# A change to a kernel

A Trainium2 kernel in raw Bass. Each change is traced through the code before it is run; then its result is given, and at the end why.

## The inputs

From the reference program:

~~~python
D_MODEL = 1024
BATCH = 1
SEQ = 512
DEPTH = 1
CHUNK = 64
N_LEFT_CHUNKS = 8
BAND = (N_LEFT_CHUNKS + 1) * CHUNK
A_HEADS = 8
A_HEAD_DIM = 64
A_WIDTH = A_HEADS * A_HEAD_DIM
REL_CLIP = 256
B_HEADS = 8
B_HEAD_DIM = 64
B_WIDTH = B_HEADS * B_HEAD_DIM
IDX_HEADS = 8
IDX_DIM = 32
TOPK_MAX = 256
Q_BLOCK = 128
ROPE_THETA = 500000.0
ROT_DIM_B = B_HEAD_DIM // 4
ROT_DIM_IDX = IDX_DIM // 4
EPS = 1e-6
NEG = -1e30
SPLIT_SIZES = (
    A_WIDTH, A_WIDTH, A_WIDTH, A_WIDTH,
    B_WIDTH, B_HEAD_DIM, B_HEAD_DIM, B_WIDTH,
    IDX_HEADS * IDX_DIM, IDX_DIM, IDX_HEADS,
    D_MODEL, D_MODEL,
)
IN_WIDTH = sum(SPLIT_SIZES)
DEPTH_2 = 2
N_MIXERS = 2
N_A_LAYERS = (DEPTH_2 + 1) // 2
N_B_LAYERS = DEPTH_2 // 2
HG_HEADS = 6
HG_KDIM = 128
HG_VDIM = 128
HG_CHUNK = 64
HG_F = HG_HEADS * HG_KDIM
HG_V = HG_HEADS * HG_VDIM
MLA_HEADS = 6
MLA_Q_LORA = 384
MLA_KV_LORA = 256
MLA_NOPE = 128
MLA_ROPE = 64
MLA_QK = MLA_NOPE + MLA_ROPE
MLA_VDIM = 128
ROPE_THETA_2 = 10000.0
MIX_W = 768
def setup_inputs(seed=0):
    out = dict(first_inputs(seed))
    for name, value in second_inputs(seed + 1).items():
        if name != "x":
            out[name + "_2"] = value
    return out
def setup_inputs(seed=0):
    import zlib
    import numpy as np
    out = dict(_drawn_inputs(seed))
    spreads = {}
    factors = {'norm_gain': 3.452,
     'b_merge': 8.0,
     'rel_bias': 5.569,
     'mix_norm_g_2': 3.402,
     'ffn_norm_g_2': 2.84,
     'mem_norm_g_2': 8.0,
     'mem_q_norm_g_2': 8.0,
     'mem_k_norm_g_2': 8.0,
     'conv_b_2': 2.913,
     'hg_lb_logits_2': 2.902,
     'hg_out_norm_g_2': 4.622,
     'mla_qa_norm_g_2': 8.0,
     'mla_kva_norm_g_2': 8.0,
     'mla_q_norm_g_2': 8.0,
     'mla_k_norm_g_2': 8.0}
    for name, (base, spread) in spreads.items():
        noise = np.random.default_rng([zlib.crc32(name.encode()), seed]).standard_normal(out[name].shape)
        drawn = base * np.exp(spread * noise) if base else spread * noise
        out[name] = __import__('jax').numpy.asarray(drawn.astype(out[name].dtype))
    for name, factor in factors.items():
        out[name] = (out[name] * factor).astype(out[name].dtype)
    return out
~~~

## The kernel

This version passes the check below. Parts that the changes do not touch are left out, as marked.

~~~python
from contextlib import ExitStack
import numpy as np
import concourse.bass as bass
from concourse import mybir
F32 = mybir.dt.float32
F32R = mybir.dt.float32r
I32 = mybir.dt.int32
I8 = mybir.dt.int8
ALU = mybir.AluOpType
ACT = mybir.ActivationFunctionType
P = 128
TOK = 512
NT = TOK // P
# ... lines 14 to 21 left out
DH = 64
# ... lines 23 to 28 left out
MLH = 6
FF = 22
# ... lines 31 to 33 left out
COLS = {}
# ... lines 35 to 54 left out
        for _ in range(nbank):
# ... lines 56 to 114 left out
JOBS, EMPTIED, NSLAB = plan_stream()
# ... lines 116 to 119 left out
def plan_heads():
    plan, idx, groups = {}, 0, {}
    for group, names, parts, m, nt in (("mk", [f"mk{l}{k}" for l in range(2) for k in range(2)], 1, 2, MEM // P),
                                       ("qm0", ["qm00", "qm01"], 1, 2, NT), ("ho", [f"ho{h}" for h in range(HG)], 1, 1, NT),
                                       ("cq", ["cq"], 3, 1, NT), ("ckv", ["ckv"], 2, 1, NT),
                                       ("qm1", ["qm10", "qm11"], 1, 2, NT), ("qn", [f"qn{h}" for h in range(MLH)], 2, 1, NT),
                                       ("kn", [f"kn{h}" for h in range(MLH)], 1, 1, NT)):
        groups[group] = (len(groups), names, m, nt)
        for a, name in enumerate(names):
            if group == "qn":
                plan[name] = (len(plan), [idx + a, idx + MLH + a // 2])
# ... lines 131 to 134 left out
HEADS, GROUPS = plan_heads()
# ... lines 136 to 141 left out
def build(nc, stream, xt_in, memt_in, pars, convp, consts, rope_tabs, toep, masks8, resets, cz_in, pos_in, out):
    with ExitStack() as ctx:
        BASE = 16512
        KB = 1024
        def at(name, shape, kb, dt=F32):
            return nc.alloc_sbuf_tensor_at(name, shape, dt, offset=BASE + int(kb * KB))
        def bank(name):
            return ctx.enter_context(nc.psum_tensor(name, [P, TOK], F32))
        def sem(name):
            return ctx.enter_context(nc.semaphore(name))
# ... lines 152 to 157 left out
        CONST = at("CONST", [P, 7, P], 80)
        IDENT, ONES, BONES, ROTB, ROTI, ROTM, CHB = (CONST[:, i, :] for i in range(7))
        CZ = at("CZ", [P, TOK], 84)
        PAR = at("PAR", [P, NCOL], 86)
        LBC = at("LBC", [P, 6 * HG], 87)
        CW = at("CW", [P, 2, FF, 8], 88)
        SB = at("SB", [P, 2, TOK], 90)
        PB = at("PB", [P, 3, TOK], 94)
        PT = at("PT", [P, 2, TOK], 100)
        SQ = at("SQ", [P, 2, TOK], 104)
        RS = at("RS", [P, TOK], 108)
        TMP = at("TMP", [P, 2, TOK], 110)
# ... lines 170 to 175 stand in the diff
        KA = at("KA", [P, 4, TOK], A0 + 8)
        VA = at("VA", [P, NT, 512], A0 + 16)
        QB = at("QB", [P, 4, TOK], A0 + 24)
        GA = at("GA", [P, 4, TOK], A0 + 32)
        GB = at("GB", [P, 4, TOK], A0 + 40)
        TP = at("TP", [P, 2, 2, TOK], A0 + 48)
        IQ = at("IQ", [P, 2, TOK], A0 + 48)
        IK = at("IK", [P, TOK], A0 + 52)
        COSI = at("COSI", [P, TOK], A0 + 54)
# ... lines 185 to 188 left out
        VB = at("VB", [P, NT, DH], A0 + 64)
        IW = at("IW", [P, NT, IDXH], A0 + 65)
        MB = at("MB", [P, 1152], A0 + 66)
        ZA = at("ZA", [P, KD, TOK], A0 + 71)
        YAH = at("YAH", [P, 4, TOK], A0 + 0, F32R)
        YAL = at("YAL", [P, 4, TOK], A0 + 8, F32R)
        YBL = at("YBL", [P, 4, TOK], A0 + 16, F32R)
        YBH = at("YBH", [P, 4, TOK], A0 + 24, F32R)
# ... lines 197 to 201 left out
        YH = at("YH", [P, KD, TOK], A0 + 0, F32R)
        YL = at("YL", [P, KD, TOK], A0 + 16, F32R)
# ... lines 204 to 206 left out
        HV = at("HV", [P, NT, HG * P], A0 + 44)
# ... lines 208 to 220 left out
        QN = at("QN", [P, MLH, TOK], A0 + 0)
        KN = at("KN", [P, MLH, TOK], A0 + 16)
        QR = at("QR", [P, 3, TOK], A0 + 32)
        KR = at("KR", [P, 3, TOK], A0 + 38)
        MV = at("MV", [P, NT, MLH * P], A0 + 44)
        CQH = at("CQH", [P, 3, TOK], A0 + 44, F32R)
        CQL = at("CQL", [P, 3, TOK], A0 + 50, F32R)
# ... lines 228 to 231 left out
        CKH = at("CKH", [P, 2, TOK], A0 + 72, F32R)
        CKL = at("CKL", [P, 2, TOK], A0 + 76, F32R)
        COSM = at("COSM", [P, TOK], A0 + 80)
        SINM = at("SINM", [P, TOK], A0 + 82)
        POSI = at("POSI", [P, TOK], A0 + 84, I32)
        KPR = at("KPR", [P, TOK], A0 + 60)
        HALF = [slice(0, DH), slice(DH, P)]
        DB = [bank(f"DB{i}") for i in range(4)]
        SC = [bank(f"SC{i}") for i in range(2)]
        TB = bank("TB")
# ... lines 242 to 244 left out
        SUMS_AT = {"mk": (SC[0], 0), "qm0": (TB, 0), "ho": (TB, 16), "cq": (SC[0], 0), "ckv": (SC[0], 4),
                   "qm1": (SC[0], 8), "qn": (SC[0], 24), "kn": (SC[0], 48)}
        QN0 = HEADS["qn0"][1][0]
        def square_at(idx):
            if idx < QN0:
                return SQ[:, idx % 2, :]
            return (SQ[:, 0, :], SQ[:, 1, :], PB[:, 0, :], PB[:, 1, :])[(idx - QN0) % 4]
# ... lines 252 to 257 left out
        slab_used = sem("slab_used")
# ... lines 259 to 263 left out
        mem_in = sem("mem_in")
        toep_in = [sem(f"toep_in{i}") for i in range(2)]
        hg_in = sem("hg_in")
        pos_ready = sem("pos_ready")
        sq_done = sem("sq_done")
        ss_done = sem("ss_done")
        std_done = sem("std_done")
        rs_ready = sem("rs_ready")
        rs_spread = sem("rs_spread")
# ... lines 273 to 278 stand in the diff
        xh_done = sem("xh_done")
        xl_done = sem("xl_done")
        x_new = sem("x_new")
        rot_done = sem("rot_done")
        roped = sem("roped")
        ilog_done = sem("ilog_done")
        irelu_done = sem("irelu_done")
        iacc_done = sem("iacc_done")
        qk_done = sem("qk_done")
# ... lines 288 to 296 left out
        hs_ss = sem("hs_ss")
        hs_std = sem("hs_std")
        hs_done = sem("hs_done")
# ... lines 300 to 386 left out
        def _(sp):
# ... lines 388 to 401 left out
        def _(pool):
# ... lines 403 to 420 left out
            for h in range(HG):
                b = HB[:, h, :]
                for l in range(8):
# ... lines 424 to 428 left out
                    if l < 7:
# ... lines 430 to 432 left out
                        ref = bv[:, :, 0, m - 1:m].broadcast_to([P, TOK // (2 * m), m])
                        nc.gpsimd.tensor_tensor(ev[:, :, 1, :], bv[:, :, 1, :], ref, ALU.subtract)
                        nc.gpsimd.tensor_tensor(ev[:, :, 0, :], ref, bv[:, :, 0, :], ALU.subtract).then_inc(lv_e, 1)
                    else:
                        bv = b.rearrange("p (n m) -> p n m", m=P)
                        nc.gpsimd.tensor_tensor(e.rearrange("p (n m) -> p n m", m=P),
                                                bv[:, :, P - 1:P].broadcast_to([P, NT, P]), bv, ALU.subtract).then_inc(lv_e, 1)
# ... lines 440 to 444 left out
        def _(pe):
            mm = nc.tensor.matmul
# ... lines 447 to 450 left out
            def feature_job(*args, **kw):
                for _ in feature_tiles(*args, **kw):
                    pass
            def feature_tiles(name, hi, lo, n=TOK, xready=None):
                job = JOBS[name]
                u = job.banks[0]
                wait_empty(u)
                o = DB[u % 4][:, 0:n]
                for k in range(job.kts):
                    sl = job.slabs[k // 8]
                    s, c = sl % SPLIT, slice(P * (k % 8), P * (k % 8) + P)
                    if k % 8 == 0:
                        pe.wait_ge(lo_done, sl + 1)
                    if xready is not None:
                        pe.wait_ge(xl_done, xready + k + 1)
                    mm(o, WH[:, s, c], hi(k), start=(k == 0), stop=False)
                    mm(o, WH[:, s, c], lo(k), start=False, stop=False)
                    last = mm(o, WL[:, s, c], hi(k), start=False, stop=(k == job.kts - 1))
                    if k % 8 == 7 or k == job.kts - 1:
# ... lines 470 to 475 stand in the diff
                pe.wait_ge(lo_done, sl + 1)
                for a, (hi, lo) in enumerate(operands):
                    wait_empty(job.banks[a])
                    o = DB[job.banks[a] % 4][:, :]
                    for k in range(job.kts):
                        i = a * job.kts + k
                        c = slice(P * i, P * i + P)
# ... lines 483 to 490 stand in the diff
                    pe.wait_ge(lo_done, sl + 1)
                    s = sl % SPLIT
                    for kk in range(per):
                        k = j * per + kk
                        if xready is not None:
                            pe.wait_ge(xl_done, xready + k + 1)
                        for t in range(tiles):
                            if k == 0:
                                wait_empty(job.banks[t])
                            o = DB[job.banks[t] % 4][:, 0:n]
                            c, ts = slice(n * kk, n * kk + n), slice(P * t, P * t + P)
# ... lines 502 to 516 stand in the diff
                for t in range(src.shape[-1] // P):
                    last = mm(o[:, P * t:P * t + P], src[:, P * t:P * t + P], IDENT, start=True, stop=True)
                return last
            def norm_sum(q, n=TOK):
                pe.wait_ge(acc_done, ACC[q] + (KD - 1 if q in SQB else 1))
                sum_cols(SC[0], PB[:, 0 if q in SQB else 2, 0:n], ONES[:, 0:1]).then_inc(ss_done, 1)
            def norm_spread(q, n=TOK):
                pe.wait_ge(rs_ready, q + 1)
                spread(SC[1], RS[:, 0:n]).then_inc(rs_spread, 1)
            def attention(seg, tb_read=None, beside=None, bank_free=None):
                n = len(seg)
                for k in range(n + 3):
                    if beside is not None and k >= 3 and k % 2 == 1:
                        next(beside, None)
                    if k < n:
# ... lines 532 to 534 left out
                        for a, (l, r) in enumerate(s["qk"]):
                            last = mm(SC[s["g"] % 2][:, 0:s["w"]], l, r, start=(a == 0), stop=(a == len(s["qk"]) - 1))
                        last.then_inc(qk_done, 1)
                    if 2 <= k < n + 2:
# ... lines 539 to 544 left out
                        for t in range(s["w"] // P):
                            last = nc.tensor.transpose(TB[:, P * t:P * t + P], PB[:, s["g"] % 3, P * t:P * t + P], IDENT)
                        last.then_inc(tr_done, 1)
                    if 3 <= k < n + 3:
# ... lines 549 to 555 left out
                        for t in range(nv):
                            last = mm(s["o"], s["v"][t], PT[:, s["g"] % 2, P * t:P * t + P], start=(t == 0), stop=(t == nv - 1))
                        last.then_inc(pv_done, 1)
            def rotate(r, mat, src, ready):
                pe.wait_ge(*ready)
                if r >= 2:
                    pe.wait_ge(roped, r - 1 if r < 8 else r)
                mm(RB[r % 2 if r < 8 else 0][:, :], mat, src, start=True, stop=True).then_inc(rot_done, 1)
            def emptied(name):
                return act_emptied, EMPTIED[JOBS[name].banks[-1]][1]
            def head_sum(group, a, part=0):
                q0, names, m, nt = GROUPS[group]
                bank_, c0 = SUMS_AT[group]
                idxs = HEADS[names[a]][1]
                c = c0 + m * nt * a
                o, idx = bank_[:, c:c + m * nt], idxs[part]
# ... lines 572 to 590 stand in the diff
                if q >= 2 and name[:2] != "ho":
                    pe.wait_ge(hs_done, q - 1)
                group = name[:2] if name[:2] in GROUPS else name[:3] if name[:3] in GROUPS else name
                n = P * GROUPS[group][3]
                src = HB[:, int(name[2]), :] if group == "ho" else (RS, RESET)[q % 2] if group == "qm0" else RH[q % 2]
                spread(bank_ if bank_ is not None else (SC[1], OB)[q % 2], src[:, 0:n]).then_inc(hs_rb, 1)
            pe.wait_ge(consts_in, 16 * 2)
            norm_sum(0)
            norm_spread(0)
            feature_job("vbiw", xh, xl, xready=0)
            feature_job("iq0", xh, xl)
            pe.wait_ge(*emptied("vbiw"))
            for t in range(NT):
# ... lines 604 to 609 left out
            rotate(0, ROTI, IQ[:, 0, :], emptied("iq0"))
            rotate(1, ROTI, IQ[:, 1, :], emptied("iq1"))
            feature_job("qa0", xh, xl)
            rotate(2, ROTI, IK[:, :], emptied("ik"))
            rotate(3, ROTB, KBT[:, :], emptied("kb"))
# ... lines 615 to 618 left out
            for i in range(1, NT):
                for h in range(IDXH):
                    if n >= 2:
                        pe.wait_ge(irelu_done, n - 1)
                    r = slice(IDXD * (h % 4), IDXD * (h % 4) + IDXD)
                    mm(SC[n % 2][:, 0:P * (i + 1)], IQ[r, h // 4, P * i:P * i + P], IK[r, 0:P * (i + 1)],
# ... lines 625 to 628 left out
            token_job("va", xh, xl, 512)
# ... lines 630 to 632 left out
            for k in range(KD):
                feature_job(f"za{k}", xh, xl)
                if k >= 4:
                    rotate(k, ROTB, QB[:, k - 4, :], emptied(f"qb{k - 4}"))
# ... lines 637 to 727 left out
            def head_spreads():
                pe.wait_ge(*emptied("hg5"))
                for h in range(HG):
                    if h >= 4:
                        pe.wait_ge(hs_done, HEADS[f"ho{h - 4}"][0] + 1)
# ... lines 733 to 736 left out
            pe.wait_ge(hs_done, HEADS["qm01"][0] + 1)
            attention(segments["m0"], (hs_std, HEADS["ho5"][0] + 1), head_spreads())
            pe.wait_ge(o_out, 10)
            pe.wait_ge(hs_done, HEADS["ho5"][0] + 1)
            def tail(l, hi, lo, ni):
# ... lines 742 to 749 left out
                with pe.Fori(0, FF // 2) as it:
                    for j in range(4):
# ... lines 752 to 762 left out
                        last.then_inc(slab_used, 1)
# ... lines 764 to 766 left out
                with pe.Fori(0, KD // 4) as it:
                    for j in range(4):
                        pe.wait_ge(dve_emptied, it * 4 + (d0 + j))
                        o = DB[(u0 + j) % 4][:, :]
                        for k in range(FF):
                            sl = s0 + 3 * j + k // 8
                            s, c = sl % SPLIT, slice(P * (k % 8), P * (k % 8) + P)
# ... lines 774 to 777 left out
                            mm(o, WH[:, s, c], GH[:, k, :], start=(k == 0), stop=False)
                            mm(o, WH[:, s, c], GL[:, k, :], start=False, stop=False)
                            last = mm(o, WL[:, s, c], GH[:, k, :], start=False, stop=(k == FF - 1))
                            if k % 8 == 7 or k == FF - 1:
                                last.then_inc(slab_used, 1)
# ... lines 783 to 786 left out
            for k in range(3):
                feature_job(f"cq{k}", xh, xl, xready=XLB[5] if k == 0 else None)
            for k in range(2):
                feature_job(f"ckv{k}", xh, xl)
            feature_job("kpe", xh, xl)
            for k in range(3):
                head_sum("cq", 0, k)
            feature_job("qm10", xh, xl)
            head_spread("cq")
            for k in range(2):
                head_sum("ckv", 0, k)
            feature_job("qm11", xh, xl)
            head_spread("ckv")
            cq, ckv = (lambda j: CQH[:, j, :], lambda j: CQL[:, j, :]), (lambda j: CKH[:, j, :], lambda j: CKL[:, j, :])
            pe.wait_ge(hs_done, HEADS["cq"][0] + 1)
            packed_job("uqn0", [cq] * 2)
            for k in range(2):
                head_sum("qm1", k)
            packed_job("uqn1", [cq] * 2)
            for k in range(2):
                head_sum("qn", k)
            packed_job("uqn2", [cq] * 2)
            for k in range(2, 4):
                head_sum("qn", k)
            head_spread("qm10")
            head_spread("qm11")
            rotate(8, ROTM, KPR[:, :], (gain_done, 1))
            packed_job("uqr0", [cq] * 2)
            for k in range(4, 6):
# ... lines 816 to 846 stand in the diff
            attention(segments["l"])
            attention(segments["m1"])
            pe.wait_ge(o_out, 18)
            tail(1, lambda j: YH1[:, j, :], lambda j: YL1[:, j, :], 6)
        @block.scalar
        def _(act):
            A = nc.scalar.activation
            split_next = [0]
            def high(n, turn=0, turns=0):
                if n >= SPLIT:
                    act.wait_ge(slab_used, turn * turns + (n - SPLIT + 1))
                act.wait_ge(raw_in[n % RING], turn * (16 * turns // RING) + 16 * (n // RING + 1))
                A(WH[:, n % SPLIT, :], RAW[:, n % RING, :], ACT.Copy).then_inc(hi_done, 1)
# ... lines 860 to 863 left out
            def job_ready(name):
                split_past(name)
                act.wait_ge(slab_used, JOBS[name].done)
            def evac(name, dst, func=ACT.Copy, t=0, width=TOK, **kw):
                job_ready(name)
                A(dst, DB[JOBS[name].banks[t] % 4][:, 0:width], func, **kw).then_inc(act_emptied, 1)
            def norm_squares(ni, src, ready, n=TOK, tiles=range(KD)):
                for k in tiles:
# ... lines 872 to 874 left out
                    A(SQ[:, k % 2, 0:n] if k else PB[:, 0, 0:n], src(k), ACT.Square).then_inc(sq_done, 1)
            def norm_std(ni, n=TOK):
# ... lines 877 to 879 left out
                A(NR[:, 0:n // P, 0], SC[0][:, 0:n // P], ACT.Sqrt, scale=1.0 / D, bias=col("eps")).then_inc(std_done, 1)
            def norm_high(ni, n=TOK, halves=None):
                for l, base in halves or ((0, XTB[ni]),):
                    for k in range(KD):
# ... lines 884 to 886 left out
                        A(XH[:, k, n * l:n * l + n], TMP[:, k % 2, 0:n], ACT.Copy).then_inc(xh_done, 1)
            def norm_rest(ni):
                norm_std(ni)
                norm_high(ni)
            def head_square(idx, src, n=TOK):
                if idx >= QN0 + 4:
                    act.wait_ge(hs_ss, idx - 3)
                elif idx >= QN0:
                    act.wait_ge(hs_ss, QN0)
                elif idx >= 2:
                    act.wait_ge(hs_ss, idx - 1)
                A(square_at(idx)[:, 0:n], src, ACT.Square).then_inc(hs_sq, 1)
# ... lines 899 to 909 stand in the diff
                for k in range(n + 2):
                    if k >= 2:
                        s = seg[k - 2]
                        g = s["g"]
                        act.wait_ge(tr_done, g + 1)
                        if g >= 2:
                            act.wait_ge(pv_done, g - 1)
                        A(PT[:, g % 2, 0:s["w"]], TB[:, 0:s["w"]], ACT.Copy).then_inc(pt_done, 1)
                    if k < n:
# ... lines 919 to 923 left out
                        A(PB[:, g % 3, 0:s["w"]], SB[:, g % 2, 0:s["w"]], ACT.Exp, scale=-1.0,
# ... lines 925 to 942 left out
            A(LBC[:, 0:18], LBC[:, 0:18], ACT.Exp).then_inc(lb_e, 1)
            job_ready("vbiw")
            A(SQ[0:72, 1, :], DB[JOBS["vbiw"].banks[0] % 4][0:72, :], ACT.Copy).then_inc(act_emptied, 1)
            evac("iq0", IQ[:, 0, :])
            act.wait_ge(vb_turned, 1)
            turned = TB[:, :].rearrange("p (t n) -> p t n", n=P)
            A(IW[:, :, :], turned[:, :, DH:DH + IDXH], ACT.Copy, scale=float(IDXH ** -0.5 * IDXD ** -0.5))
            A(VB[:, :, :], turned[:, :, 0:DH], ACT.Copy).then_inc(vb_turned, 1)
            evac("iq1", IQ[:, 1, :])
            evac("ik", IK[:, :])
            evac("kb", KBT[:, :])
            evac("qa0", QA[:, 0, :], scale=DH ** -0.5)
            evac("qa1", QA[:, 1, :], scale=DH ** -0.5)
            n = 0
            for i in range(1, NT):
                w = P * (i + 1)
                for h in range(IDXH):
# ... lines 960 to 962 left out
                    A(SB[:, n % 2, 0:w], SC[n % 2][:, 0:w], ACT.Relu).then_inc(irelu_done, 1)
# ... lines 964 to 1003 left out
            def mixer_squares(*tiles):
                norm_squares(3, lambda k: X[:, k, :], lambda k: act.wait_ge(x_new, k + 1), tiles=tiles)
# ... lines 1006 to 1021 left out
            for k in range(HG):
# ... lines 1023 to 1030 left out
                A(HK[:, k, :], b[:, :], ACT.Sigmoid, scale=-1.0).then_inc(act_emptied, 1)
# ... lines 1032 to 1034 left out
            for k in range(HG):
                act.wait_ge(act_emptied, EMPTIED[JOBS[f"hf{k}"].banks[0]][1])
                A(HB[:, k, :], HB[:, k, :], ACT.Ln, scale=LBC[:, 30 + k:31 + k], bias=LBC[:, 24 + k:25 + k]).then_inc(hf_ln, 1)
# ... lines 1038 to 1041 left out
            def head_out(h):
                act.wait_ge(ho_mm, h + 1)
                A(HQ[:, h, :], OB[:, :], ACT.Copy).then_inc(ho_out, 1)
                act.wait_ge(ho_out, h + 1)
                square(h + 2, HQ[:, h, :])
            def square(use, src):
                if use >= 2:
                    act.wait_ge(hs_ss, sq0 + use - 1)
                A(TMP[:, use % 2, :], src, ACT.Square).then_inc(hs_sq, 1)
            for h in range(HG):
                for l in range(7):
                    act.wait_ge(lv_e, 8 * h + l + 1)
                    A(SB[:, l % 2, :], SB[:, l % 2, :], ACT.Exp).then_inc(lv_x, 1)
# ... lines 1055 to 1057 left out
                A(SQ[:, h % 2, :], HB[:, h, :], ACT.Exp).then_inc(lv_x, 1)
                A(SB[:, 1, :], SB[:, 1, :], ACT.Exp).then_inc(lv_x, 1)
# ... lines 1060 to 1070 left out
                if h == 4:
                    act.wait_ge(act_emptied, EMPTIED[JOBS["hg4"].banks[0]][1])
                    A(HGT[:, 0:5, :], HGT[:, 0:5, :], ACT.Silu).then_inc(hg_silu, 1)
# ... lines 1074 to 1076 left out
            A(HGT[:, 5, :], HGT[:, 5, :], ACT.Silu).then_inc(hg_silu, 1)
            group_std("ho", 1.0 / P, 0)
            attention(segments["m0"])
            def tail(l, ni):
# ... lines 1081 to 1084 left out
                with act.Fori(0, FF // 2) as it:
                    for jj in range(2):
                        act.wait_ge(cv_g, it * 2 + (base + 2 * l + jj + 1))
                        for e, dst in ((0, SB), (1, PB)):
# ... lines 1089 to 1091 left out
                            act.wait_ge(slab_used, it * 4 + (s0 + j + 1))
                            A(dst[:, jj, :], DB[(u0 + j) % 4][:, :], ACT.Identity, scale=w[:, 4 * e + 2:4 * e + 3],
                              bias=w[:, 4 * e + 3:4 * e + 4]).then_inc(cv_i, 1)
                        act.wait_ge(dve_emptied, it * 4 + (EMPTIED[u0 + 2 * jj][1]))
                        A(PT[:, jj, :], SB[:, jj, :], ACT.Silu).then_inc(cv_s, 1)
# ... lines 1097 to 1105 left out
            for k in range(3):
                evac(f"cq{k}", CQ[:, k, :])
            for k in range(2):
                evac(f"ckv{k}", CKV[:, k, :])
            act.wait_ge(act_emptied, EMPTIED[JOBS["ckv1"].banks[0]][1])
            for k in range(3):
                head_square(HEADS["cq"][1][k], CQ[:, k, :])
            group_std("cq", 1.0 / 384, 0)
            evac("kpe", KPE[:, :])
            for k in range(2):
                head_square(HEADS["ckv"][1][k], CKV[:, k, :])
            evac("qm10", QM1[:, 0, :])
            group_std("ckv", 1.0 / 256, 0)
            evac("qm11", QM1[:, 1, :])
            act.wait_ge(act_emptied, EMPTIED[JOBS["qm11"].banks[0]][1])
            for k in range(2):
                head_square(HEADS[f"qm1{k}"][1][0], QM1[:, k, :])
            group_std("qm1", 1.0, 1)
            for k, t in enumerate((SINM, COSM)):
                act.wait_ge(ang_done, k + 1)
                A(t[:, :], PB[:, 2 * k, :], ACT.Sin).then_inc(sin_done, 1)
            act.wait_ge(sin_done, 2)
            def evacuated(name, t=0):
                act.wait_ge(act_emptied, EMPTIED[JOBS[name].banks[t]][1])
            for k in range(3):
                for t in range(2):
                    evac(f"uqn{k}", QN[:, 2 * k + t, :], t=t)
                evacuated(f"uqn{k}", 1)
                for h in (2 * k, 2 * k + 1):
                    head_square(HEADS[f"qn{h}"][1][0], QN[:, h, :])
            for k in range(3):
                evac(f"uqr{k // 2}", QR[:, k, :], t=k % 2)
# ... lines 1138 to 1160 stand in the diff
            tail(1, 6)
        @block.vector
        def _(dve):
            V = nc.vector
            chain = [0]
            def link(ins):
                chain[0] += 1
                ins.then_inc(dve_chain, 1)
                dve.wait_ge(dve_chain, chain[0])
            def add_square(ni, k, n=TOK):
# ... lines 1171 to 1173 left out
                V.tensor_tensor(PB[:, 0, 0:n], PB[:, 0, 0:n], SQ[:, k % 2, 0:n], ALU.add).then_inc(acc_done, 1)
            def norm_root(ni, n=TOK):
                nt = n // P
                link(V.reciprocal(NR[:, 0:nt, :], NR[:, 0:nt, :]))
                V.tensor_copy(RS[:, 0:n].rearrange("p (t n) -> p t n", n=P), NR[:, 0:nt, :].broadcast_to([P, nt, P])
                              ).then_inc(rs_ready, 1)
                dve.wait_ge(rs_spread, ni + 1)
            def norm(ni, srcs):
# ... lines 1182 to 1189 left out
                for a in range(len(srcs) + 1):
                    if a < len(srcs):
                        src, gain, _ = srcs[a]
                        if base + a >= 2:
                            dve.wait_ge(xl_done, base + a - 1)
                        V.scalar_tensor_tensor(TMP[:, a % 2, 0:n], src, gain, SC[1][:, 0:n], ALU.mult, ALU.mult).then_inc(xt_done, 1)
                    if a:
                        src, _, (k, c) = srcs[a - 1]
# ... lines 1198 to 1200 left out
            def x_norm(ni, gain):
                norm(ni, [(X[:, k, :], col(gain, k), (k, slice(0, TOK))) for k in range(KD)])
            def split_out(hi, lo, src, signal=None):
                link(V.tensor_copy(hi, src))
                last = V.tensor_tensor(lo, src, hi.bitcast(F32), ALU.subtract)
# ... lines 1206 to 1209 left out
            def rope(r, x, cos, sin):
                dve.wait_ge(rot_done, r + 1)
                if r:
                    dve.wait_ge(roped, r)
                link(V.tensor_tensor(TMP[:, 0, :], RB[r % 2 if r < 8 else 0][:, :], sin, ALU.mult))
                link(V.tensor_tensor(x, x, cos, ALU.mult))
                V.tensor_tensor(x, x, TMP[:, 0, :], ALU.add).then_inc(roped, 1)
            def add_to_x(name, k):
                j = JOBS[name]
                dve.wait_ge(slab_used, j.done)
                V.tensor_tensor(X[:, k, :], X[:, k, :], DB[j.banks[0] % 4][:, :], ALU.add).then_inc(dve_emptied, 1)
                dve.wait_ge(dve_emptied, EMPTIED[j.banks[0]][1])
                sq = PB[:, 2, :] if k == 0 else PB[:, 1, :]
                link(V.tensor_tensor(sq, X[:, k, :], X[:, k, :], ALU.mult))
                if k:
                    last = V.tensor_tensor(PB[:, 2, :], PB[:, 2, :], sq, ALU.add)
                    link(last) if k < KD - 1 else last.then_inc(acc_done, 1)
            def group_roots(group):
                g, names, m, nt = GROUPS[group]
                dve.wait_ge(hs_std, HEADS[names[-1]][0] + 1)
                n = m * nt * len(names)
                link(V.reciprocal(HR[:, g % 2, 0:n, 0], HR[:, g % 2, 0:n, 0]))
            def head_copy(group, a, dst=None):
                g, names, m, nt = GROUPS[group]
                q = HEADS[names[a]][0]
                if dst is None:
                    dst = RH[q % 2]
# ... lines 1237 to 1244 stand in the diff
                return (SC[1], OB)[q % 2][:, 0:n]
            def group_out(s):
                dve.wait_ge(pv_done, s["g"] + 1)
                p, src = s["grp"], s["bank"][:, :]
                if s["kind"] in "ab":
                    gate, hi, lo = (GA, YAH, YAL) if s["kind"] == "a" else (GB, YBH, YBL)
                    t = p
                    link(V.tensor_tensor(TMP[:, 0, :], src, gate[:, p, :], ALU.mult))
                    src = TMP[:, 0, :]
                    yield
                else:
                    hi, lo, t = {"m0": (YH, YL, 6 + p), "m1": (YH1, YL1, 6 + p), "l": (YH1, YL1, p)}[s["kind"]]
                link(V.tensor_copy(hi[:, t, :], src))
                yield
                V.tensor_tensor(lo[:, t, :], src, hi[:, t, :].bitcast(F32), ALU.subtract).then_inc(o_out, 1)
                if src is not s["bank"]:
                    dve.wait_ge(o_out, s["group"] + 1)
            def attention(seg, beside=None):
                n, leaving = len(seg), []
                for k in range(n + 4):
                    for _ in range(2 if beside is not None and k >= 2 else 0):
                        next(beside, None)
                    if k < n:
# ... lines 1268 to 1274 left out
                        V.tensor_tensor_reduce(out=SB[:, g % 2, 0:s["w"]], in0=SC[g % 2][:, 0:s["w"]], in1=s["bias"],
                                               scale=-1.0, scalar=3.0e38, op0=ALU.add, op1=ALU.min,
                                               accum_out=ST[:, g % 4:g % 4 + 1]).then_inc(bm_done, 1)
                    if 1 <= k <= n:
# ... lines 1279 to 1282 left out
                        V.tensor_scalar(PB[:, g % 3, 0:s["w"]], PB[:, g % 3, 0:s["w"]], ST[:, 16 + g % 4:17 + g % 4],
# ... lines 1284 to 1286 left out
                    while leaving and seg[0]["kind"][0] == "m" and next(leaving[0], "left") != "left":
                        pass
                    if leaving and next(leaving[0], "left") == "left":
# ... lines 1290 to 1295 left out
            c0 = COLS["lb"][0]
# ... lines 1297 to 1344 left out
            for k in range(KD):
                j = JOBS[f"pab{k}"]
                dve.wait_ge(slab_used, j.done)
# ... lines 1348 to 1362 left out
            for k in range(KD):
                V.scalar_tensor_tensor(X[:, k, :], X[:, k, :], col("final_gain", k), SC[1][:, :], ALU.mult, ALU.mult).then_inc(x_new, 1)
# ... lines 1365 to 1371 left out
            for l in range(2):
                for k in range(2):
# ... lines 1374 to 1376 left out
                    V.scalar_tensor_tensor(MKT[l][:, k, :], MKT[l][:, k, :], col(f"mk{l}"), r, ALU.mult, ALU.mult).then_inc(hs_done, 1)
# ... lines 1378 to 1387 left out
            def query_norm(k):
                r = DB[(JOBS["hg5"].banks[0] + k + 1) % 4][:, :]
                dve.wait_ge(hs_rb, HEADS[f"qm0{k}"][0] + 1)
                V.scalar_tensor_tensor(QM[:, k, :], QM[:, k, :], col("mq0"), r, ALU.mult, ALU.mult).then_inc(hs_done, 1)
            for h in range(HG):
# ... lines 1393 to 1421 left out
                def place(l):
# ... lines 1423 to 1431 left out
                    if l < 8:
                        V.copy_predicated(PT[:, h % 2, :].rearrange("p (t n) -> p t n", t=NT),
                                          MSK[:, l:l + 1, :].broadcast_to([P, NT, P]),
                                          s[:, :].rearrange("p (t n) -> p t n", t=NT)).then_inc(lv_cp, 1)
# ... lines 1436 to 1445 left out
            def head_outputs():
# ... lines 1447 to 1451 left out
                for h in range(HG):
                    dve.wait_ge(hs_rb, HEADS[f"ho{h}"][0] + 1)
# ... lines 1454 to 1460 left out
                    V.tensor_tensor(YL[:, h, :], TMP[:, 1, :], YH[:, h, :].bitcast(F32), ALU.subtract).then_inc(hs_done, 1)
                    dve.wait_ge(hs_done, HEADS[f"ho{h}"][0] + 1)
# ... lines 1463 to 1466 left out
            def tail(l, ni, gain):
# ... lines 1468 to 1472 left out
                u0, base, c0 = ja.banks[0], FF * l, chain[0]
                d0 = EMPTIED[u0][1]
                V.drain().then_inc(cv_g, 2)
                with dve.Fori(0, FF // 2) as it:
                    for jj in range(2):
                        pair = it * 2 + (base + jj)
                        for e, dst in ((0, SB), (1, PB)):
# ... lines 1480 to 1485 left out
                            dve.wait_ge(dve_chain, it * 6 + (c0 + 3 * jj + e + 1))
# ... lines 1487 to 1490 left out
                        V.tensor_tensor(TMP[:, jj, :], PT[:, jj, :], PB[:, jj, :], ALU.mult).then_inc(cv_g, 1)
# ... lines 1492 to 1495 left out
                        dve.wait_ge(dve_chain, it * 6 + (c0 + 3 * jj + 3))
# ... lines 1497 to 1501 left out
                with dve.Fori(0, KD // 4) as it:
                    for j in range(4):
                        dve.wait_ge(slab_used, it * 12 + (s0 + 3 * j + 3))
                        x = X[:, bass.ds(it * 4 + j, 1), :].rearrange("p o n -> p (o n)")
                        V.tensor_tensor(x, x, DB[(u0 + j) % 4][:, :], ALU.add).then_inc(dve_emptied, 1)
                        if l == 0:
                            dve.wait_ge(dve_emptied, it * 4 + EMPTIED[u0 + j][1])
                            V.tensor_tensor(PB[:, 1, :], x, x, ALU.mult).then_inc(dve_chain, 1)
                            dve.wait_ge(dve_chain, it * 8 + (c1 + 2 * j + 1))
                            V.tensor_tensor(PB[:, 2, :], PB[:, 2, :], PB[:, 1, :], ALU.add).then_inc(dve_chain, 1)
# ... lines 1512 to 1517 left out
            ang, turns, arg = PB[:, 0, :], PB[:, 1, :], PB[:, 2, :]
# ... lines 1519 to 1522 left out
            for i, (dst, quarter) in enumerate(((PB[:, 0, :], 0.0), (PB[:, 2, :], 0.25))):
# ... lines 1524 to 1533 left out
            for k in range(3):
                link(V.scalar_tensor_tensor(TMP[:, 0, :], CQ[:, k, :], col("qa", k), r, ALU.mult, ALU.mult))
                split_out(CQH[:, k, :], CQL[:, k, :], TMP[:, 0, :], hs_done if k == 2 else None)
            dve.wait_ge(hs_done, HEADS["cq"][0] + 1)
            group_roots("ckv")
            head_copy("ckv", 0)
            r = head_root("ckv")
            for k in range(2):
                link(V.scalar_tensor_tensor(TMP[:, 0, :], CKV[:, k, :], col("kva", k), r, ALU.mult, ALU.mult))
                split_out(CKH[:, k, :], CKL[:, k, :], TMP[:, 0, :], hs_done if k == 1 else None)
            dve.wait_ge(hs_done, HEADS["ckv"][0] + 1)
            dve.wait_ge(act_emptied, EMPTIED[JOBS["kpe"].banks[0]][1])
            V.tensor_scalar(KPR[:, :], KPE[:, :], col("kn", 1), None, ALU.mult).then_inc(gain_done, 1)
# ... lines 1547 to 1549 left out
            for k in range(2):
                r = head_root(f"qm1{k}")
                V.scalar_tensor_tensor(QM1[:, k, :], QM1[:, k, :], col("mq1"), r, ALU.mult, ALU.mult).then_inc(hs_done, 1)
            dve.wait_ge(sin_done, 2)
            rope(8, KPR[:, :], COSM[:, :], SINM[:, :])
            dve.wait_ge(roped, 9)
            group_roots("qn")
            head_copy("qn", 0)
            for h in range(MLH):
                if h < MLH - 1:
                    head_copy("qn", h + 1)
                r, half = head_root(f"qn{h}"), HALF[h % 2]
# ... lines 1562 to 1570 stand in the diff
                if h < MLH - 1:
                    head_copy("kn", h + 1)
                r, half = head_root(f"kn{h}"), HALF[h % 2]
                link(V.scalar_tensor_tensor(KN[:, h, :], KN[:, h, :], col("kn"), r, ALU.mult, ALU.mult))
                V.tensor_tensor(KR[half, h // 2, :], KPR[half, :], r[half], ALU.mult).then_inc(hs_done, 1)
            attention(segments["l"])
            attention(segments["m1"])
            tail(1, 6, "ffn1")
def host_layout(inputs):
    f = {k: np.asarray(v) for k, v in inputs.items()}
# ... lines 1581 to 1585 left out
    def tiles(w):
        return w.reshape(-1, P, w.shape[1]).transpose(1, 0, 2)
    def feature(name, w):
        t = tiles(w)
        for a, n in enumerate(JOBS[name].slabs):
            part = t[:, 8 * a:8 * a + 8, :]
            stream[n, :, :part.shape[1] * P] = part.reshape(P, -1)
    def packed(name, ws):
        stream[JOBS[name].slabs[0], :, :P * JOBS[name].kts * len(ws)] = np.concatenate(
            [tiles(w) for w in ws], 1).reshape(P, -1)
    def token(name, w):
        t, slabs = tiles(w), JOBS[name].slabs
        per = t.shape[1] // len(slabs)
        for a, n in enumerate(slabs):
            part = t[:, per * a:per * a + per, :]
            stream[n, :, :per * w.shape[1]] = part.reshape(P, -1)
    def c(w, k):
        return w[:, P * k:P * k + P]
    feature("vbiw", np.concatenate([vb, iw, np.zeros((D, P - DH - IDXH), np.float32)], 1))
# ... lines 1605 to 1655 left out
    qn, kn = f["mla_q_norm_g_2"][0], f["mla_k_norm_g_2"][0]
# ... lines 1657 to 1683 left out
    part, free = np.arange(P)[:, None], np.arange(P)[None, :]
# ... lines 1685 to 1712 left out
def kernel(**inputs):
# ... lines 1714 to 1716 left out
    arrays, args = {}, []
    for name, a in host_layout(inputs).items():
        a = np.ascontiguousarray(a)
        arrays[f"in_{name}_dram"] = a
        args.append(nc.dram_tensor(f"in_{name}_dram", a.shape, mybir.dt.from_np(a.dtype), kind="ExternalInput").ap())
# ... lines 1722 to 1726 left out
~~~

## The check

Each version is built for the chip and then run in the instruction-level simulator with its race detector on. The run must end, and the outputs must be finite and agree with the reference within bounds. A version can fail by a data race, a semaphore race, a deadlock, NaN or inf, wrong values, a read of memory that it has not written, or a refusal by the build. The simulator fills memory that was never written with NaN and refuses most reads of bytes that still belong to an earlier tile.

## Change 1, to the kernel above

~~~diff
--- before.py
+++ after.py
@@ -170,6 +170,7 @@
         ST = at("ST", [P, 32], 114)
         NR = at("NR", [P, NT, 1], 114.25)
         HR = at("HR", [P, 2, 24, 1], 114.375)
+        KS = at("KS", [P, 1, NT], 114.625)
         MX8 = at("MX8", [P, 8], 114.75)
         A0 = 115
         QA = at("QA", [P, 4, TOK], A0 + 0)
@@ -273,6 +274,8 @@
         hs_bc = sem("hs_bc")
         hs_rb = sem("hs_rb")
         kpe_sq = sem("kpe_sq")
+        kpe_ss = sem("kpe_ss")
+        kn_sum = sem("kn_sum")
         vb_turned = sem("vb_turned")
         acc_done = sem("acc_done")
         xt_done = sem("xt_done")
@@ -470,6 +473,9 @@
                         last.then_inc(slab_used, 1)
                     yield
             def packed_job(name, operands):
+                for _ in packed_tiles(name, operands):
+                    pass
+            def packed_tiles(name, operands):
                 job = JOBS[name]
                 sl = job.slabs[0]
                 s = sl % SPLIT
@@ -483,8 +489,13 @@
                         mm(o, WH[:, s, c], hi(k), start=(k == 0), stop=False)
                         mm(o, WH[:, s, c], lo(k), start=False, stop=False)
                         last = mm(o, WL[:, s, c], hi(k), start=False, stop=(k == job.kts - 1))
-                last.then_inc(slab_used, 1)
-            def token_job(name, hi, lo, n, tiles=NT, xready=None):
+                    if a == len(operands) - 1:
+                        last.then_inc(slab_used, 1)
+                    yield
+            def token_job(*args, **kw):
+                for _ in token_tiles(*args, **kw):
+                    pass
+            def token_tiles(name, hi, lo, n, tiles=NT, xready=None):
                 job = JOBS[name]
                 per = job.kts // len(job.slabs)
                 for j, sl in enumerate(job.slabs):
@@ -502,15 +513,18 @@
                             mm(o, hi(k)[:, ts], WH[:, s, c], start=(k == 0), stop=False)
                             mm(o, lo(k)[:, ts], WH[:, s, c], start=False, stop=False)
                             last = mm(o, hi(k)[:, ts], WL[:, s, c], start=False, stop=(k == job.kts - 1))
-                    last.then_inc(slab_used, 1)
+                        if kk == per - 1:
+                            last.then_inc(slab_used, 1)
+                        yield
             def xh(k):
                 return XH[:, k, :]
             def xl(k):
                 return XL[:, k, :]
-            def sum_cols(o, sq, mat, start=True, stop=True):
+            def sum_cols(o, sq, mat, start=True, stop=True, step=None):
                 m, nt = mat.shape[-1], sq.shape[-1] // P
                 for t in range(nt):
-                    last = mm(o[:, m * t:m * t + m], sq[:, P * t:P * t + P], mat, start=start and t == 0,
+                    c = t * (step or m)
+                    last = mm(o[:, c:c + m], sq[:, P * t:P * t + P], mat, start=start and t == 0,
                               stop=stop and t == nt - 1)
                 return last
             def spread(o, src):
@@ -572,19 +586,12 @@
                 mat = BONES[:, 0:P:DH] if m == 2 else ONES[:, 0:1]
                 sq = (TMP[:, a % 2, :] if group in ("qm0", "ho") else square_at(idx))[:, 0:P * nt]
                 pe.wait_ge(hs_sq, idx + 1)
-                if group == "kn":
-                    if a == 0:
-                        pe.wait_ge(kpe_sq, 1)
-                    sum_cols(o, sq, mat, a == 0, False)
-                    sum_cols(o, PB[:, 2, :], BONES[:, 0:1], False, a == MLH - 1).then_inc(hs_ss, 1)
-                    return
-                many = group == "qn"
-                if many and part == 1:
-                    mat = BONES[:, DH * (a % 2):DH * (a % 2) + 1]
-                last = sum_cols(o, sq, mat, part == 0 and (a == 0 or not many),
-                                part == len(idxs) - 1 and (a == MLH - 1 or not many))
-                if not (many and part == 1 and a % 2 == 0):
-                    last.then_inc(hs_ss, 1)
+                if group == "qn":
+                    o = bank_[:, c0 + 8 * (a // 2) + (a % 2) * (part == 0):c0 + 8 * (a // 2) + 8]
+                    mat = BONES[:, 0:P:DH] if part else mat
+                    sum_cols(o, sq, mat, part == 0 and a == 0, part == 1 and a == MLH - 2, 2).then_inc(hs_ss, 1)
+                else:
+                    sum_cols(o, sq, mat, part == 0, part == len(idxs) - 1).then_inc(hs_ss, 1)
             def head_spread(name, bank_=None):
                 q = HEADS[name][0]
                 pe.wait_ge(hs_bc, q + 1)
@@ -816,31 +823,46 @@
                 head_sum("qn", k)
             packed_job("uqr1", [cq])
             pe.drain().then_inc(arena_free, 1)
-            for k in range(4):
-                head_sum("qn", k, 1)
+            for k in range(2):
+                head_sum("qn", 2 * k, 1)
             pe.wait_ge(hs_done, HEADS["ckv"][0] + 1)
-            packed_job("ukn0", [ckv] * 4)
-            for k in range(4, 6):
-                head_sum("qn", k, 1)
-            packed_job("ukn1", [ckv] * 2)
+            ukn0, ukn1 = packed_tiles("ukn0", [ckv] * 4), packed_tiles("ukn1", [ckv] * 2)
+            uv0, uv1 = token_tiles("uv0", *ckv, 384), token_tiles("uv1", *ckv, 384)
+            def turn(k):
+                rotate(9 + k, ROTM, QR[:, k, :], (hs_done, HEADS[f"qn{2 * k + 1}"][0] + 1))
+            def key_sums(*heads):
+                for h in heads:
+                    head_sum("kn", h)
+            next(ukn0)
+            head_sum("qn", 4, 1)
+            for _ in ukn0:
+                pass
+            pe.wait_ge(hs_std, HEADS["qn5"][0] + 1)
+            pe.wait_ge(kpe_sq, 1)
+            sum_cols(SC[0][:, 72:76], PB[:, 2, :], BONES[:, 0:1]).then_inc(kpe_ss, 1)
+            next(ukn1)
             head_spread("qn0")
+            next(ukn1)
             head_spread("qn1")
-            for k in range(2):
-                head_sum("kn", k)
-            token_job("uv0", *ckv, 384)
+            key_sums(0, 1)
+            next(uv0)
             head_spread("qn2")
+            key_sums(2)
+            next(uv0)
             head_spread("qn3")
-            for k in range(2, 4):
-                head_sum("kn", k)
-            token_job("uv1", *ckv, 384)
+            turn(0)
+            key_sums(3)
+            next(uv1)
             head_spread("qn4")
+            key_sums(4, 5)
+            turn(1)
+            next(uv1)
             head_spread("qn5")
-            for k in range(4, 6):
-                head_sum("kn", k)
-            for k in range(3):
-                rotate(9 + k, ROTM, QR[:, k, :], (hs_done, HEADS[f"qn{2 * k + 1}"][0] + 1))
+            turn(2)
             for h in range(MLH):
                 head_spread(f"kn{h}")
+            for job in (ukn1, uv0, uv1):
+                next(job, None)
             pe.wait_ge(roped, 12)
             pe.wait_ge(hs_done, HEADS["kn5"][0] + 1)
             pe.wait_ge(*emptied("uv1"))
@@ -899,11 +921,13 @@
             def group_std(group, scale, eps):
                 g, names, m, nt = GROUPS[group]
                 act.wait_ge(hs_ss, HEADS[names[-1]][1][-1] + 1)
+                if group == "kn":
+                    act.wait_ge(kn_sum, 1)
                 if g >= 2:
                     act.wait_ge(hs_bc, HEADS[list(GROUPS.values())[g - 1][1][0]][0])
                 bank_, c = SUMS_AT[group]
                 n = m * nt * len(names)
-                A(HR[:, g % 2, 0:n, 0], bank_[:, c:c + n], ACT.Sqrt, scale=scale,
+                A(HR[:, g % 2, 0:n, 0], HR[:, g % 2, 0:n, 0] if group == "kn" else bank_[:, c:c + n], ACT.Sqrt, scale=scale,
                   bias=col("eps", eps)).then_inc(hs_std, len(names))
             def attention(seg, after=None):
                 n = len(seg)
@@ -1138,23 +1162,20 @@
                 evacuated(f"uqr{k // 2}", k % 2)
                 head_square(HEADS[f"qn{2 * k}"][1][1], QR[:, k, :])
             A(PB[:, 2, :], KPE[:, :], ACT.Square).then_inc(kpe_sq, 1)
+            group_std("qn", 1.0, 2)
             for h in range(4):
                 evac("ukn0", KN[:, h, :], t=h)
-            group_std("qn", 1.0, 2)
             evacuated("ukn0", 3)
             for h in range(2):
                 head_square(HEADS[f"kn{h}"][1][0], KN[:, h, :])
             for h in range(4, 6):
                 evac("ukn1", KN[:, h, :], t=h - 4)
-            for h in range(2, 4):
+            evacuated("ukn1", 1)
+            for h in range(2, 6):
                 head_square(HEADS[f"kn{h}"][1][0], KN[:, h, :])
-            for t in range(NT):
-                evac("uv0", MV[:, t, 0:384], t=t, width=384)
-            evacuated("ukn1", 1)
-            for h in range(4, 6):
-                head_square(HEADS[f"kn{h}"][1][0], KN[:, h, :])
-            for t in range(NT):
-                evac("uv1", MV[:, t, 384:768], t=t, width=384)
+            for k in range(2):
+                for t in range(NT):
+                    evac(f"uv{k}", MV[:, t, 384 * k:384 * k + 384], t=t, width=384)
             group_std("kn", 1.0 / 192, 0)
             attention(segments["l"])
             attention(segments["m1"])
@@ -1237,8 +1258,11 @@
                     if q >= 2:
                         dve.wait_ge(hs_rb, q - 1)
                 w = m * nt
+                c = slice(w * a, w * a + w)
+                if group == "qn":
+                    c = slice(8 * (a // 2) + a % 2, 8 * (a // 2) + 8, 2)
                 V.tensor_copy(dst[:, 0:P * nt].rearrange("p (t n) -> p t n", n=P // m),
-                              HR[:, g % 2, w * a:w * a + w, :].broadcast_to([P, w, P // m])).then_inc(hs_bc, 1)
+                              HR[:, g % 2, c, :].broadcast_to([P, w, P // m])).then_inc(hs_bc, 1)
             def head_root(name, n=TOK):
                 q = HEADS[name][0]
                 dve.wait_ge(hs_rb, q + 1)
@@ -1562,9 +1586,17 @@
                 link(V.scalar_tensor_tensor(QN[:, h, :], QN[:, h, :], col("qn"), r, ALU.mult, ALU.mult))
                 V.scalar_tensor_tensor(QR[half, h // 2, :], QR[half, h // 2, :], col("qn", 1)[half], r[half], ALU.mult,
                                        ALU.mult).then_inc(hs_done, 1)
-            dve.wait_ge(hs_done, HEADS["qn5"][0] + 1)
-            for k in range(3):
-                rope(9 + k, QR[:, k, :], COSM[:, :], SINM[:, :])
+                if h == 4:
+                    dve.wait_ge(kpe_ss, 1)
+                    dve.wait_ge(hs_ss, HEADS["kn5"][1][0] + 1)
+                    g, c = GROUPS["kn"][0], SUMS_AT["kn"][1]
+                    link(V.tensor_copy(KS[:, 0, :], SC[0][:, 72:76]))
+                    V.tensor_tensor(HR[:, g % 2, 0:24, 0].rearrange("p (h t) -> p h t", t=NT),
+                                    SC[0][:, c:c + 24].rearrange("p (h t) -> p h t", t=NT),
+                                    KS[:, :, :].broadcast_to([P, MLH, NT]), ALU.add).then_inc(kn_sum, 1)
+                if h >= 3:
+                    k = h - 3
+                    rope(9 + k, QR[:, k, :], COSM[:, :], SINM[:, :])
             group_roots("kn")
             head_copy("kn", 0)
             for h in range(MLH):
~~~

### Trace

1. The diff, in order.
- SBUF: `KS`, 16 bytes at 114.625 KB. New semaphores `kpe_ss` and `kn_sum`.
- `packed_job` and `token_job` now run generators, `packed_tiles` and `token_tiles`, that yield per operand and per `kk`; `slab_used` moves inside the loops.
- `sum_cols` gains `step`. `head_sum` interleaves qn pairs in SC[0] 24..48, and the kn sums no longer add KPE.
- The PE tail is reordered around ukn0, ukn1, uv0 and uv1, with the KPE sum in SC[0] 72..76.
- ACT: `group_std("kn")` reads HR and waits `kn_sum`; the qn root moves before the ukn0 evacuations; the kn squares move before uv0.
- DVE: `head_copy` takes a strided slice for qn, HR is filled from PSUM at h == 4, and the ropes move into the qn loop.

2. Space. HR is 2*24*4 = 192 bytes from 114.375, ending at 114.5625. KS ends at 114.640625 and MX8 begins at 114.75, so nothing overlaps.

3. qn columns. Part 0, a = 0 takes `o` from 24 at offsets 0, 2, 4, 6. For a = 1, `o` is 25..32, seven wide, and its last write 6:7 fits. For a = 4, 5 the base is 40. Part 1 for a = 0, 2, 4 uses `BONES[:, 0:P:DH]`, m = 2, step 2, so column 2t receives the lower half and 2t+1 the upper, matching the two heads. The reader `slice(8 * (a // 2) + a % 2, 8 * (a // 2) + 8, 2)` gives four entries: a = 0: 0,2,4,6; a = 3: 9,11,13,15; a = 5: 17,19,21,23. Writer and reader agree.

4. Written bits. Does a start flag hurt an open group? The Trainium skill's PSUM page says `first_mm` clears the bits of the whole bank but not its data. For qn only a = 0, part 0, t = 0 starts; no other start in SC[0] falls before part 1 of a = 4. The KPE sum starts after `pe.wait_ge(hs_std, HEADS["qn5"][0] + 1)`, so the qn columns have been read. Each kn head then starts its own disjoint four columns in 48..72, finished within one call; earlier data stays. KPE at 72..76 is disjoint too. Nothing accumulates onto cleared bits.

5. `hs_ss` counts. Let b be qn0's first index. Part 0 gives b..b+5, part 1 uses idx + 6 + a//2: b+6, b+7, b+8, now incremented by a = 0, 2, 4. Three increments as `plan_heads` counts; kn holds b+9..b+14. The old code incremented on odd a, also three. The totals stand.

6. Can ACT stall before ukn0? `group_std("qn")` needs b+9, so part 1 of a = 4, which PE issues after `next(ukn0)`. That tile needs `lo_done` for ukn0, whose split must come before ACT's `evac("ukn0")`. The body of `split_past` is left out. The same dependency is printed elsewhere: `group_std("cq")` precedes `evac("kpe")` on ACT, while PE runs `feature_job("kpe")` before `head_sum("cq", ...)`. So the splitting runs at least one slab past the job named, and ukn0, 2*4*128 = 1024 columns, is one slab following uqr1. The wait can be met. `wait_empty` for ukn0 concerns banks that ACT evacuated before its qn squares.

7. PE against ACT. ukn1 tiles wait for ukn0 evacuations, which need `slab_used` for ukn0, raised at a = 3 before the yield. `key_sums(0, 1)` needs squares that ACT makes after ukn0. Squares kn2..kn5 wait `hs_ss` idx - 3: b+8, b+9, b+10, b+11, hence at most the sum of kn1, issued before `next(uv0)`. ACT therefore reaches uv0. uv0 has kts 2, so two trips, the second raising `slab_used` at `kk == per - 1`; both are issued before `next(uv1)`, whose banks need uv0 evacuated. Evacuation order on ACT remains ukn0, ukn1, uv0, uv1, matching the `EMPTIED` counts. No cycle appears. The final `next(job, None)` merely ends generators already at their last yield.

8. PE against DVE, with Q the index of qn0. Spread qn0 needs `hs_bc` Q+1, copied right after the roots. Spread qn2 needs Q+3, copied at h = 1, and `hs_done` Q+1 from h = 0. Spread qn4 needs Q+5, copied at the top of h = 3, ahead of rope 9. `turn(0)` needs `hs_done` for qn1, then rope 9 at h = 3 needs `rot_done` 10: already issued. `turn(1)` needs `hs_done` of qn3 and `roped` 10, both from h = 3. Spread qn5 needs the copy at the top of h = 4. At h = 4 DVE waits `kpe_ss` and kn5's sum, and PE issues `key_sums(4, 5)` before `turn(1)`. `turn(2)` needs `roped` 11 (rope 10 at h = 4) and qn5 done at h = 5; rope 11 follows. The chain drains.

9. Does a rotate overwrite a spread? RB's definition is left out. `rotate(8, ...)` follows the spreads of qm10 and qm11 and waits only `gain_done`, raised before DVE reads those spreads, so RB[0] cannot be SC[1] or OB in code that works. SC[0] holds live qn sums then. Successive ropes share RB[0], guarded by `pe.wait_ge(roped, r - 1 if r < 8 else r)`.

10. Dropped wait: `dve.wait_ge(hs_done, HEADS["qn5"][0] + 1)` before the ropes. Rope 11 reads QR[:, 2] written by qn5 moments earlier on the same queue; the VectorE page warns that the pipeline drain does not cover a read-after-write. Here `rot_done` 12 comes from a rotate that waited `hs_done` of qn5, so the value has landed. Ropes 9 and 10 are covered likewise.

11. The h == 4 addition. `KS` is written through `link`, hence waited before the add. The add takes one PSUM input and one SBUF input broadcast [P,1,4] to [P,6,4], legal by the PSUM page's limit of one PSUM tensor input. PE has finished every SC[0] write (`kpe_ss`, `hs_ss` b+15) and its next SC[0] use is attention, after `hs_done` of kn5: no bank collision. The HR slot for kn is qm1's, two groups back, whose copies preceded; qn's copies read the other slot. ACT waits `kn_sum` before its in-place square root, and `group_roots("kn")` waits `hs_std`. The value is sum(KN²) + sum(KPE²), scaled 1/192, as before.

12. Weighing. The riskiest new access is the DVE read of SC[0] for all kn sums and its write into HR; it is closed by `dve.wait_ge(hs_ss, HEADS["kn5"][1][0] + 1)`, `kpe_ss` and `kn_sum`. The residual doubt is the unprinted splitting lookahead of step 6. The forecast is a pass.

Verdict before the run: it passes the check (chance of passing: 85 in 100).

### Result

The version passed the check.

## Why change 1 passed

A near version failed with a data race:

~~~text
PsumBankConflict: PSUM bank conflict (core 0): Activation READ(SC0) and the earlier PE WRITE(SC0) both use PSUM bank 4, partitions 0-31, and nothing orders them: the earlier instruction is PE instruction #5395 and engine Activation is only synchronized with PE instructions through #5376.
Prior Instruction I-5604 :  PE Matmult wait:S[kpe_sq]>=1 out=[dt.float32@SC0_set+72:[[512, 128], [1, 1]]] in=[dt.float32@CONST_55_set+256:[[896, 128], [1, 1]], dt.float32@PB_61_set+1024:[[1536, 128], [1, 128]]] start_tensor_calc=True stop_tensor_calc=False tile_size=(128, 128) tile_position=(0, 0) 
[cut]
~~~

From that version to this one:

~~~diff
--- before.py
+++ after.py
@@ -838,4 +838,5 @@
             for _ in ukn0:
                 pass
+            pe.wait_ge(hs_std, HEADS["qn5"][0] + 1)
             pe.wait_ge(kpe_sq, 1)
             sum_cols(SC[0][:, 72:76], PB[:, 2, :], BONES[:, 0:1]).then_inc(kpe_ss, 1)
~~~

The easiest break is the new KPE sum in SC[0]. `sum_cols(SC[0][:, 72:76], ...)` writes columns that the qn and kn sums do not use, but ACT's qn root reads columns 24 to 48 of the same bank. Disjoint columns do not help: the PSUM page says two engines on one bank and quadrant at once collide, and that software must keep them apart.

`pe.wait_ge(hs_std, HEADS["qn5"][0] + 1)` keeps it right. `group_std` attaches `.then_inc(hs_std, len(names))` to the root, so PE writes KPE only after that read completes. The kn sums follow on PE, and the kn root now reads HR instead of SC[0].

The near version lacks exactly this line. Its message pairs an ACT read of SC0 with a PE write at SC0+72 that waits only `kpe_sq`. ACT was ordered only through PE #5376, the write is #5395. The 19 steps fit: three remaining ukn0 operands of two k-tiles and three matmuls make 18, then the sum's first matmul. So #5376 is likely the last one of `head_sum("qn", 4, 1)`. `kpe_sq` precedes the root on ACT, so it cannot order the root's read.

The DVE read of SC[0] is held by `kpe_ss` and `hs_ss`.

On a chip. No chip run of this version is shown, and a pass in the simulator leaves that open.

The trace in hindsight. Step 4 quoted the deciding wait, but credited it with the columns having been read; the bank conflict with ACT's root goes unnamed, since step 11 treats only DVE's read. Step 12 names another access as riskiest.

Step 9 is false in "waits only `gain_done`": `rotate(8, ...)` also executes `pe.wait_ge(roped, r - 1 if r < 8 else r)`, so it waits for `roped` 8 as well. Its conclusion about RB is unaffected.

Step 6 is false where it says that `wait_empty` for ukn0 concerns banks that ACT evacuated before its qn squares. The four operands of ukn0 are held at once and so take all four DB banks, among them that of uqr1, which ACT evacuates after the six squares of QN. That evacuation still precedes the qn root on ACT, so no deadlock follows from it.

Steps 6 and 9 rested on left-out lines: the body of `split_past`, the slab order after uqr1, and RB's definition. The pass settles the splitting doubt and shows no conflict through RB in the simulator.

To carry over. When a change moves a PSUM sum earlier into a bank another engine still reads, look for a wait on that reader's completion, even where the columns are disjoint.
